# A change to a kernel

A Trainium2 kernel in raw Bass. Each change is traced through the code before it is run; then its result is given, and at the end why.

## The inputs

From the reference program:

~~~python
D_MODEL = 1024
BATCH = 1
SEQ = 2048
DEPTH = 1
D_MIX = D_MODEL
D_LRU = D_MIX // 2
D_HY = D_MIX - D_LRU
LRU_HEADS = 8
LRU_HEAD_DIM = D_LRU // LRU_HEADS
LRU_CONV = 4
LRU_C = 8.0
HY_ORDER = 2
HY_CONV = 3
HY_BANDS = 16
HY_EMB = 2 * HY_BANDS + 1
HY_FFN = 64
HY_FAST_DECAY_PCT = 0.3
HY_SLOW_DECAY_PCT = 1.5
HY_DECAY_TARGET = 1e-2
D_IN = 2 * D_LRU + (HY_ORDER + 1) * D_HY
N_GROUPS = 4
EXPERTS_PER_GROUP = 8
N_EXPERTS = N_GROUPS * EXPERTS_PER_GROUP
TOP_K = 2
D_EXPERT = D_MODEL // 2
MOE_BLOCK = 128
EPS = 1e-6
kernel_name = "hybrid_lru_hyena_hmoe_encoder"
~~~

The reference program's inputs, by name, type and shape:

~~~text
x: float32 [1, 2048, 1024]
norm_mix_g: float32 [1, 1024]
w_in: float32 [1, 1024, 2560]
lru_conv_w: float32 [1, 4, 512]
lru_conv_b: float32 [1, 512]
lru_wr_f: float32 [1, 8, 64, 64]
lru_br_f: float32 [1, 512]
lru_wi_f: float32 [1, 8, 64, 64]
lru_bi_f: float32 [1, 512]
lru_lambda_f: float32 [1, 512]
lru_wr_b: float32 [1, 8, 64, 64]
lru_br_b: float32 [1, 512]
lru_wi_b: float32 [1, 8, 64, 64]
lru_bi_b: float32 [1, 512]
lru_lambda_b: float32 [1, 512]
hy_conv_w: float32 [1, 3, 1536]
hy_conv_b: float32 [1, 1536]
hy_filt_w1: float32 [1, 33, 64]
hy_filt_b1: float32 [1, 64]
hy_filt_freq1: float32 [1, 64]
hy_filt_w2: float32 [1, 64, 64]
hy_filt_b2: float32 [1, 64]
hy_filt_freq2: float32 [1, 64]
hy_filt_w3: float32 [1, 64, 2048]
hy_skip: float32 [1, 2, 512]
grp_norm_lru_g: float32 [1, 512]
grp_norm_hy_g: float32 [1, 512]
w_out: float32 [1, 1024, 1024]
norm_ffn_g: float32 [1, 1024]
router_group_w: float32 [1, 1024, 4]
router_group_b: float32 [1, 4]
router_expert_w: float32 [1, 1024, 32]
router_expert_b: float32 [1, 32]
exp_w1: float32 [1, 32, 1024, 512]
exp_w3: float32 [1, 32, 1024, 512]
exp_w2: float32 [1, 32, 512, 1024]
norm_final_g: float32 [1024]
~~~

## The kernel

This version passes the check below. Parts that the changes do not touch are left out, as marked.

~~~python
import math
from contextlib import ExitStack
import numpy as np
import concourse.bass as bass
from concourse import mybir
from concourse.bass import ds
P = 128
SEQ, D = 2048, 1024
CH = 512
KC = D // P
CT = CH // P
NCHUNK = SEQ // 512
EPS = 1e-6
N = 2 * SEQ
R = 64
N1, N2 = P, N // P
HALF = N1 // 2
PAIRS = N2 // 2
NT = 16
N_GROUPS, PER_GROUP = 4, 8
N_EXP = N_GROUPS * PER_GROUP
D_EXP = 512
N_BLOCKS = SEQ * 2 // P + N_EXP
LEAD = 2
N_SLOTS = (LEAD + N_BLOCKS) * P
IDX_COLS = LEAD + N_BLOCKS + 2
F32, F16, I32 = mybir.dt.float32, mybir.dt.float16, mybir.dt.int32
# ... lines 28 to 31 left out
    def __init__(self, eng, sem, base=0):
        self.eng, self.sem, self.base, self.n = eng, sem, base, 0
# ... lines 34 to 37 left out
BASE = 16
# ... lines 39 to 55 left out
def in_place(nc, ctx, name, shape):
    offset = -(-nc.sbuf_base // 32) * 32
    low = ctx.enter_context(nc.sbuf_tensor(f"{name}_lo", shape, F32R))
    return low, nc.alloc_sbuf_tensor_at(f"{name}_raw", shape, F32, offset=offset)
def norm_and_filters(nc, dram, h_hi, h_lo, X, invn, ident, kst_out, marks):
    GROUPS = 4
# ... lines 62 to 65 left out
    with ExitStack() as ctx:
        sb = lambda name, shape, dt=F32: ctx.enter_context(nc.sbuf_tensor(name, shape, dt))
        sem = PhaseSemaphores(nc, ctx)
        feats_in, vec_in, w2_in, gain_in, ident_in, f_in = (sem(n, 0) for n in ("feats_in", "vec_in", "w2_in", "gain_in", "ident_in", "f_in"))
        x_in, dec_in = [sem(f"x_in{g}", 0) for g in range(GROUPS)], [sem(f"dec_in{s}", 0) for s in range(4)]
# ... lines 71 to 84 left out
        gain = sb("gain", [P, D])
# ... lines 86 to 97 left out
        pair = lambda name: ctx.enter_context(nc.psum_tensor(name, [P, 2, CH], F32))
        pk, pa = [pair("fk0"), pair("fk1")], [pair("fp0"), pair("fp1")]
        flat = [pk[n // 2][:, n % 2, :] for n in range(4)]
        junk = pa[1].rearrange("p a n -> p (a n)")
# ... lines 102 to 157 left out
        def _(pe):
# ... lines 159 to 177 left out
            def generate(j):
                if j >= 2:
                    pe.wait_ge(k_ready, j - 1)
                for o in range(2):
                    for h in range(2):
                        rows, out = slice(R * h, R * h + R), slice(R * (h ^ o), R * (h ^ o) + R)
# ... lines 184 to 216 left out
        def _(act):
            for g in range(GROUPS):
                act.dma_start(X[:, g * per:(g + 1) * per, :], x_t[:, g * per:(g + 1) * per, :]).then_inc(x_in[g], 16)
            def square(first, last):
                for i in range(first, last):
                    if i % per == 0:
                        act.wait_ge(x_in[i // per], 16)
                    if i:
                        act.wait_ge(squares, i)
                    act.activation(junk, X[:, i, :], ACT.Square, accum_out=ssq[:, i:i + 1]).then_inc(squares, 1)
            def root(n):
# ... lines 228 to 330 left out
Q_CONV_W, Q_CONV_B, Q_BR, Q_BI, Q_LAM = 0, 4, (5, 7), (6, 8), (9, 10)
Q_HW, Q_HB, Q_GA, N_Q = 11, 20, 23, 25
Q_EXP = (25, 26)
def project_and_lru(nc, dram, h_hi, h_lo, invn, ident, ps, kst_out, marks):
    with ExitStack() as ctx:
        sb = lambda name, shape, dt=F32: ctx.enter_context(nc.sbuf_tensor(name, shape, dt))
        sem = PhaseSemaphores(nc, ctx)
# ... lines 338 to 341 left out
        exp_ready, tanh_ready, sqrt_ready, scanned, y_ready, y_out = (
# ... lines 343 to 358 left out
        I, Q = [spread_out.rearrange("p b l g n -> p (b l g n)"), hc[:, 1, :]], tst.rearrange("p t n -> p (t n)")
# ... lines 360 to 378 left out
        after = lambda f, n=3: 4 * f + n + 1
# ... lines 380 to 387 left out
        marks.update(weighed=weighed, xraw=xraw, WG=WG, fs=fs, mm_done=mm_done, evac=evac, tr_evac=tr_evac, xc_ready=xc_ready, sa_out=sa_out,
                     gates_done=after(gate_place[CT - 1] + 3), projected=after(place["g", CT - 1]),
                     last_chunk=lambda n: after(place["g", CT - 1], n))
        block = yield
        @block.sync
        def _(sp):
# ... lines 394 to 401 left out
            def store_y(c):
                sp.wait_ge(y_ready, c + 1)
                sp.dma_start(dram["YT"][:, :, c, :].rearrange("t p n -> p t n"), Q.rearrange("p (t n) -> p t n", n=P)).then_inc(y_out, 16)
            rows = [("lru_conv_w", Q_CONV_W), ("lru_conv_b", Q_CONV_B), ("lru_br_f", 5), ("lru_bi_f", 6),
# ... lines 406 to 449 left out
        def _(pe):
            def project(j):
                f, s = place[TILES[j]], j % 2
                pe.wait_ge(w_low, j + 1)
                for n in range(NCHUNK):
                    at_least(pe, evac, after(f - 1, n))
                    out = pj[n].rearrange("p (t q) -> p t q", q=P)
                    for k in range(KC):
                        cols = slice(k * P, k * P + P)
                        hi, lo = h_hi[:, 4 * n:4 * n + 4, cols], h_lo[:, 4 * n:4 * n + 4, cols]
# ... lines 460 to 475 left out
            def gate_quarters(c):
                pe.wait_ge(xc_ready, c + 1)
                pe.wait_ge(wg_in, 16 * 8 * (c + 1))
                for kind in range(2):
                    for n in range(NCHUNK):
# ... lines 481 to 483 left out
                        for d in range(2):
                            for h in range(2):
                                rows, out = halves[h], halves[h ^ d]
# ... lines 487 to 631 left out
        def _(dve):
# ... lines 633 to 676 left out
            def gate_result(c):
                by_row = lambda a: a.rearrange("p (n q) -> p n q", n=HALF)
                for n in range(NCHUNK):
                    rows = slice(n * HALF // NCHUNK, (n + 1) * HALF // NCHUNK)
# ... lines 681 to 743 left out
def conv(nc, dram, h_at, ps, kst_out, marks):
    with ExitStack() as ctx:
        sb = lambda name, shape, dt=F32: ctx.enter_context(nc.sbuf_tensor(name, shape, dt))
        sem = PhaseSemaphores(nc, ctx)
# ... lines 748 to 758 left out
        at = lambda name, shape, offset, dt=F32: nc.alloc_sbuf_tensor_at(name, shape, dt, offset=offset)
# ... lines 760 to 858 left out
        def _(pe):
# ... lines 860 to 883 left out
            def inverse(n):
# ... lines 885 to 936 left out
        def _(act):
# ... lines 938 to 948 left out
            def high(k):
                if k % 2 == 0:
                    act.wait_ge(wo_in[k // 2], 16)
                act.activation(w_hi[:, k, :], w_raw[:, k, :], ACT.Copy, scale=gAB[:, k // 4, k % 4:k % 4 + 1]).then_inc(w_high, 1)
# ... lines 953 to 962 left out
            for l in range(NT):
# ... lines 964 to 967 left out
                act.activation(spread_out[:, c % 3, l % 2 * 2, :], (pz, *pk)[l % 3][:, 0, :], ACT.Copy).then_inc(a_act, 1)
# ... lines 969 to 982 left out
        def _(dve):
# ... lines 984 to 1000 left out
            def low(k):
                dve.wait_ge(w_high, k + 1)
                dve.scalar_tensor_tensor(out=w_lo[:, k, :], in0=w_raw[:, k, :], scalar=gAB[:, k // 4, k % 4:k % 4 + 1], in1=w_hi[:, k, :].bitcast(F32),
                                         op0=ALU.mult, op1=ALU.subtract).then_inc(w_low, 1)
# ... lines 1005 to 1038 left out
    B, Inv = np.zeros((HALF, 2, N2, 2, N2)), np.zeros((HALF, 2, N2, 2, N2))
# ... lines 1040 to 1072 left out
def output_projection(nc, dram, ident, marks):
    NL = N_GROUPS + N_EXP
    with ExitStack() as ctx:
        sb = lambda name, shape, dt=F32: ctx.enter_context(nc.sbuf_tensor(name, shape, dt))
        sem = PhaseSemaphores(nc, ctx)
        stage_in, gate_in = [sem(f"stage5_in{s}", 0) for s in range(3)], [sem(f"gate5_in{s}", 0) for s in range(2)]
        y_in, x_in = [sem(f"y_in{s}", 0) for s in range(4)], [sem(f"x5_in{s}", 0) for s in range(2)]
# ... lines 1080 to 1089 left out
        LG, tables, next_phase = yield sem
# ... lines 1091 to 1093 left out
        X2 = sb("X2", [P, 4, D])
        rw, both = sb("rw", [P, KC, R]), sb("both", [P, NL])
        rb = sb("rb", [P, NL])
        gain = sb("gain_ffn", [P, D])
# ... lines 1098 to 1104 left out
        junk = sb("junk5", [P, D])
        st = sb("st5", [P, 2, 12])
        bank = lambda name: ctx.enter_context(nc.psum_tensor(name, [P, 512], F32))
# ... lines 1108 to 1115 left out
        def at_least(eng, s, count):
            if count > 0:
                eng.wait_ge(s, count)
        @block.sync
        def _(sp):
# ... lines 1121 to 1130 left out
            def load_x(t):
                at_least(sp, x2_ready, 2 * t - 2)
                for g in range(2):
                    sp.dma_start(xt[HALF * g:HALF * g + HALF, t % 2, :], x_t[t, g]).then_inc(x_in[t % 2], 16)
# ... lines 1135 to 1165 left out
            sp.wait_ge(table_in, 16 * len(tables))
        @block.gpsimd
        def _(pool):
            def order_quarters(t):
                pool.wait_ge(h_ready, t + 1)
                at_least(pool, h_out, 16 * t)
                pool.tensor_copy(h_quarters[:, :, :, :], h[:, t % 2, :].rearrange("p (q a k) -> p q k a", q=4, k=KC)).then_inc(quartered, 1)
# ... lines 1173 to 1185 left out
        def _(pe):
            def collect(t):
                pe.wait_ge(stage_in[t // 2 % 3], 16 * (t // 6) + 16)
                at_least(pe, zb_split, t)
                for g in range(2):
                    rows = slice(g * HALF, g * HALF + HALF)
# ... lines 1192 to 1212 left out
            def logits(n, tiles=slice(0, 2)):
# ... lines 1214 to 1217 left out
                for k in range(KC):
                    rows = slice(k % 2 * R, k % 2 * R + R)
# ... lines 1220 to 1266 left out
        def _(act):
            def first_half(t):
# ... lines 1269 to 1271 left out
                act.activation(sq[:, s, :], yt[:, t % 4, :], ACT.Square).then_inc(sq_ready, 1)
                at_least(act, projB, 2 * t - 2)
                act.activation(y_hi[:, s, 0, :], yt[:, t % 4, :], ACT.Copy).then_inc(ya_round, 1)
            def second_half(t):
# ... lines 1276 to 1280 left out
                act.activation(junk[:, 0:CH], z[:, s, :], ACT.Square, accum_out=st[:, s, 8:9]).then_inc(z_squared, 1)
                act.wait_ge(z_turned, t + 1)
                act.activation(y_hi[:, s, 1, :], pz[:, :], ACT.Copy).then_inc(zb_round, 1)
            def turned(t):
                for b in range(2):
                    act.wait_ge(tr, 2 * t + b + 1)
                    at_least(act, lg_mm, t // 2)
                    act.activation(hT[:, 4 * b:4 * b + 4, t % 2, :], by_k(pt[b]), ACT.Copy).then_inc(hT_ready, 1)
                act.wait_ge(quartered, t + 1)
                act.dma_start(dram["H2"][t * P:t * P + P, :], h_quarters.rearrange("p q k a -> p (q k a)")).then_inc(h_out, 16)
            def copy_logits(n):
                act.wait_ge(lg_mm, n + 1 + n // (NT // 2 - 1))
                at_least(act, folded, n)
                act.activation(lgS[:, :], lgT, ACT.Copy).then_inc(lg_copied, 1)
            first_half(0)
            second_half(0)
            for t in range(NT):
                s, q = t % 2, t % 4
                act.wait_ge(ms_inv, t + 1)
                act.activation(st[:, s, 4:6], st[:, s, 2:4], ACT.Sqrt).then_inc(rms_ready, 1)
# ... lines 1301 to 1308 left out
                act.dma_start(dram["X2"][t], X2[:, q, :]).then_inc(x2_out[q], 16)
                at_least(act, s2_ready, t)
                act.wait_ge(z_squared, min(t + 2, NT))
                act.activation(junk[:, :], X2[:, q, :], ACT.Square, accum_out=st[:, s, 9:10]).then_inc(s2_ready, 1)
                act.wait_ge(ms2_inv, t + 1)
                act.activation(st[:, s, 7:8], st[:, s, 6:7], ACT.Sqrt).then_inc(rs2, 1)
# ... lines 1315 to 1320 left out
        def _(dve):
            def add_bias(n):
                dve.wait_ge(folded, n + 1)
                dve.tensor_tensor(LG[:, 2 * n:2 * n + 2, :], pl, rb[:, :].unsqueeze(1).broadcast_to([P, 2, NL]), ALU.add).then_inc(lg_ready, 1)
# ... lines 1325 to 1331 left out
            def split_a(t):
# ... lines 1333 to 1335 left out
                dve.tensor_tensor(y_lo[:, s, 0, :], yt[:, t % 4, :], y_hi[:, s, 0, :].bitcast(F32), ALU.subtract).then_inc(ya_split, 1)
            def split_b(t):
                s = t % 2
                dve.wait_ge(zb_round, t + 1)
                dve.tensor_tensor(y_lo[:, s, 1, :], pz[:, :], y_hi[:, s, 1, :].bitcast(F32), ALU.subtract).then_inc(zb_split, 1)
# ... lines 1341 to 1343 left out
            for t in range(NT):
# ... lines 1345 to 1349 left out
                dve.tensor_scalar(st[:, s, 0:1], psq[:, 0:1], 1.0 / CH, EPS, ALU.mult, ALU.add).then_inc(ms, 1)
                dve.wait_ge(ms, t + 1)
                dve.reciprocal(st[:, s, 2:4], st[:, s, 0:2]).then_inc(ms_inv, 1)
# ... lines 1353 to 1355 left out
                dve.wait_ge(x_in[s], 32 * (t // 2) + 32)
# ... lines 1357 to 1377 left out
                dve.tensor_scalar(st[:, s, 10:11], st[:, s, 9:10], 1.0 / D, EPS, ALU.mult, ALU.add).then_inc(ms2, 1)
                dve.wait_ge(ms2, t + 1)
                dve.reciprocal(st[:, s, 6:7], st[:, s, 10:11]).then_inc(ms2_inv, 1)
# ... lines 1381 to 1385 left out
                dve.scalar_tensor_tensor(out=h[:, s, :], in0=X2[:, q, :], scalar=st[:, s, 7:8],
                                         in1=gain[:, :], op0=ALU.mult, op1=ALU.mult).then_inc(h_ready, 1)
            add_bias(NT // 2 - 1)
        yield
def route(nc, marks):
    NL = N_GROUPS + N_EXP
    FAR = 99.0
    with ExitStack() as ctx:
        sem = PhaseSemaphores(nc, ctx)
        steps, e_ready, exp_done, M_ready, counted = (sem(n) for n in ("r_steps", "e_ready", "exp_done", "M_ready", "counted"))
        place_ready, idx_mm, hit = sem("place_ready"), sem("idx_mm"), sem("hit")
        row_ready, col_ready, weight_mm = sem("row_ready"), sem("col_ready"), sem("weight_mm")
# ... lines 1398 to 1404 stand in the diff
            cursor[where] = offset + math.prod(shape[1:]) * (2 if dt == F16 else 4)
            return nc.alloc_sbuf_tensor_at(name, shape, dt, offset=offset)
        tri, ones, pos8, thr, tok, line, again, pad, quarter = (tables[n] for n in ("tri", "ones", "pos8", "thr", "tok", "line", "again", "pad", "quarter"))
        hit16, row16, col16 = (put("wy", n, [P, 2, NT, width], F16) for n, width in (("hit16", IDX_COLS), ("row16", P), ("col16", IDX_COLS)))
        row, col = put("wy", "row", [P, 2, NT, P], F32R), put("wy", "col", [P, 2, NT, 2, IDX_COLS], F32R)
        gates, g_hi, g_lo, slots = put("wy", "gates", [P, 2, NT]), put("wy", "g_hi", [P, 2, NT], F32R), put("wy", "g_lo", [P, 2, NT], F32R), put("wy", "slots", [P, 2, NT], I32)
        sb = lambda name, shape, dt=F32: put("xg", name, shape, dt)
        blank, token, pick = sb("blank", [P, IDX_COLS]), sb("token", [P, IDX_COLS], F16), sb("pick", [P, 4, 4, P // 4], F16)
# ... lines 1413 to 1418 left out
        M = [sb(f"M{i}", [P, NT, N_GROUPS, PER_GROUP]) for i in range(2)]
        Ms, tri16, ones16 = sb("Ms", [P, N_EXP, NT], F16), sb("tri16", [P, P], F16), sb("ones16", [P, P], F16)
        base, total = sb("base", [P, N_EXP * NT]), sb("total", [P, N_EXP])
        over = sb("over", [P, N_EXP, NT - 1])
        nb, cum = sb("nb", [P, N_EXP]), sb("cum", [P, N_EXP])
# ... lines 1424 to 1429 stand in the diff
        block = yield
        @block.gpsimd
        def _(pool):
            by_quarter = ident[:, :].rearrange("p (j b) -> p j b", j=4)
# ... lines 1434 to 1462 left out
        def _(act):
            act.activation(tri16[:, :], tri[:, :], ACT.Copy).then_inc(tables_ready, 1)
            act.activation(ones16[:, :], ones[:, :], ACT.Copy).then_inc(tables_ready, 1)
# ... lines 1466 to 1469 left out
            for c in range(2):
                act.wait_ge(hit, BASE + 2 * c + 2)
                act.activation(row[:, c, :, :], row16[:, c, :, :], ACT.Copy).then_inc(row_ready, 1)
        @block.vector
        def _(dve):
# ... lines 1475 to 1487 left out
            dve.tensor_tensor(e4[:, :, :], lg, over_last(m4[:, :], 4), ALU.subtract).then_inc(e_ready, 1)
# ... lines 1489 to 1493 left out
            dve.tensor_tensor(ex[:, :], m2[:, :], m1[:, :], ALU.subtract).then_inc(e_ready, 1)
# ... lines 1495 to 1529 left out
            for c in range(2):
                dve.tensor_tensor(hit16[:, c, :, :], across(line[:, 0:IDX_COLS], IDX_COLS), over_last(place[:, 0, c, :], IDX_COLS), ALU.is_equal).then_inc(hit, 1)
                dve.tensor_tensor(row16[:, c, :, :], across(line[:, :], P), over_last(place[:, 1, c, :], P), ALU.is_equal).then_inc(hit, 1)
                dve.wait_ge(hit, BASE + 2 * c + 2)
                dve.tensor_tensor(col16[:, c, :, :], hit16[:, c, :, :], over_last(tok[:, :], IDX_COLS), ALU.mult).then_inc(place_ready, 1)
            step(dve.tensor_copy(g_hi[:, :, :], gates[:, :, :]))
            step(dve.tensor_tensor(g_lo[:, :, :], gates[:, :, :], g_hi[:, :, :].bitcast(F32), ALU.subtract))
            def weigh(c, parts=(0, 1)):
                for part in parts:
                    g = (g_hi, g_lo)[part]
                    dve.tensor_tensor(col[:, c, :, part, :], hit16[:, c, :, :], over_last(g[:, c, :].bitcast(F32), IDX_COLS), ALU.mult).then_inc(col_ready, 1)
            weigh(0, (0,))
            dve.wait_ge(idx_mm, BASE + 1)
            dve.tensor_scalar(token[:, :], pr[:, 0:IDX_COLS], 1.0, 1.0, ALU.max, ALU.subtract).then_inc(token_ready, 1)
            step(dve.tensor_scalar(blank[:, :], pr[:, 0:IDX_COLS], 0.0, pad[:, 0:1], ALU.is_equal, ALU.mult))
            dve.scalar_tensor_tensor(out=spot[:, :], in0=pr[:, 0:IDX_COLS], scalar=-1.0, in1=blank[:, :], op0=ALU.add, op1=ALU.add).then_inc(idx_set, 1)
            dve.wait_ge(picked, BASE + 1)
# ... lines 1547 to 1552 stand in the diff
                dve.tensor_tensor(weight[:, :], weight[:, :], pw[:, IDX_COLS:2 * IDX_COLS], ALU.add).then_inc(weight_set, 1)
            marks["set_weight"] = set_weight
        yield
def experts(nc, dram, ident, marks):
    with ExitStack() as ctx:
        sb = lambda name, shape, dt=F32: ctx.enter_context(nc.sbuf_tensor(name, shape, dt))
        sem = PhaseSemaphores(nc, ctx)
        FT = D_EXP // P
        SLABS = KC + FT
# ... lines 1562 to 1576 stand in the diff
        marks["wh_at"] = -(-nc.sbuf_base // 32) * 32
        wh = [sb("wh_hi", [P, KC, D], F32R), sb("wh_lo", [P, KC, D], F32R)]
        marks["wy_at"] = nc.sbuf_base
# ... lines 1580 to 1591 stand in the diff
        py = [bank("pyy0"), bank("pyy1")]
        marks["banks"] = p1, p3, bank("pidx"), bank("pweights"), bank("pquarter")
        marks["ident"] = ident
        x_turned = xT.rearrange("p (j k b) -> p k j b", j=4, k=KC)
        by_part = lambda w, j: w[:, j:j + 2, :].rearrange("p t (c f) -> p c t f", c=2)
        by_j = lambda x: x.rearrange("p k (j b) -> p k j b", j=4)
        def per_block(eng, name, body, following=None, on=lambda e, r: None):
            B = eng.alloc_register(f"block_{name}")
            eng.reg_mov(B, 0)
            def blocks_of(e, r):
                n = eng.value_load(nblk[0:1, 0, ds(e, 1)], min_val=1, max_val=NT)
                with eng.Fori(0, n):
                    body(e, eng.snap(B))
                    on(e, r)
                    eng.reg_add(B, B, 1)
            with eng.Fori(0, N_EXP // 2 - (1 if following else 0)) as e2:
                for r in range(2):
                    blocks_of(e2 * 2 + r, r)
                    if following:
                        following(e2 * 2 + r + 1, eng.snap(B), 1 - r)
            if following:
                blocks_of(N_EXP - 2, 0)
                following(N_EXP - 1, eng.snap(B), 1)
                blocks_of(N_EXP - 1, 1)
            return eng.snap(B)
        def clear_results(dve):
            dve.memset(py[0][:, :], 0.0)
            dve.memset(py[1][:, :], 0.0).then_inc(y_done, 1)
        marks["clear_results"] = clear_results
        block = yield
        @block.sync
        def _(sp):
            with sp.Fori(0, N_EXP) as e:
                for pair in range(PAIRS):
                    if pair < D_PAIRS:
                        sp.wait_ge(lowered, BASE + (e - 1) * D_PAIRS + pair + 1)
                    else:
                        sp.wait_ge(lowered_last, BASE + e)
                    j = 2 * pair
                    if pair < H_PAIRS:
                        for c, name in enumerate(("exp_w1", "exp_w3")):
                            src = dram[name].rearrange("o e (p k) f -> p (o e) k f", p=P)[:, ds(e, 1), j:j + 2]
                            sp.dma_start(slabs[:, pair, c], src.rearrange("p a k f -> p (a k) f")).then_inc(raw_in[pair], 16)
                    else:
                        for k in (j - KC, j - KC + 1):
                            src = dram["exp_w2"].rearrange("o e (k p) f -> p (o e) k f", p=P)[:, ds(e, 1), k]
                            sp.dma_start(raw[:, KC + k, :], src.rearrange("p a f -> p (a f)")).then_inc(raw_in[pair], 16)
        @block.gpsimd
        def _(pool):
            def gather_first():
                for j in range(4):
                    pool.indirect_dma_start(out=xg[:, j, :], out_offset=None, in_=quarter_rows,
                                            in_offset=bass.IndirectOffsetOnAxis(ap=idx[:, j, LEAD:LEAD + 1], axis=0)).then_inc(xg_in, 16)
            def gather(B):
                pool.tensor_copy(cur[:, :], idx[:, :, ds(B + LEAD, 1)].rearrange("p j a -> p (j a)")).then_inc(idx_ready, 1)
                pool.wait_ge(idx_ready, BASE + B)
                pool.sem_inc(pool_passed, 1)
                for j in range(4):
                    pool.indirect_dma_start(out=xg[:, j, :], out_offset=None, in_=quarter_rows,
                                            in_offset=bass.IndirectOffsetOnAxis(ap=cur[:, j:j + 1], axis=0)).then_inc(xg_in, 16)
            def gather_after(B):
                pool.wait_ge(trx, BASE + B + 1)
                pool.wait_ge(xg_in, B * 64 + 64)
                gather(B + 1)
            def scatter(B):
                pool.wait_ge(y_evac, BASE + B + 1)
                pool.tensor_copy(cur_spot[:, :], spot[:, ds(B, 1)]).then_inc(spot_ready, 1)
                pool.wait_ge(spot_ready, BASE + B + 1)
                pool.sem_inc(pool_passed, 1)
                pool.indirect_dma_start(out=rows, out_offset=bass.IndirectOffsetOnAxis(ap=cur_spot[:, :], axis=0),
                                        in_=yb[:, :], in_offset=None, compute_op=ALU.add).then_inc(y_out, 16)
            def split_last(e, B, r):
                pool.wait_ge(rounded, BASE + e * PAIRS + PAIRS)
                hi, lo = (v[:, r * FT + 2:r * FT + 4, :] for v in wy)
                pool.tensor_tensor(lo, raw[:, SLABS - 2:SLABS, :], hi.bitcast(F32), ALU.subtract).then_inc(lowered_last, 1)
            def added(B):
                pool.wait_ge(y_out, B * 16 + 16)
                pool.sem_inc(y_added, 1)
            rows = dram["X2"].rearrange("t p d -> (t p) d")
            quarter_rows = dram["H2"].rearrange("t (q d) -> (t q) d", q=4)
            pool.wait_ge(marks["idx_set"], BASE + 2)
            gather_first()
            gather_after(0)
            split_last(0, 0, 0)
            def body(e, B):
                scatter(B)
# ... lines 1678 to 1689 stand in the diff
            pe.reg_mov(e1, 0)
            pe.reg_mov(place1, 0)
            def products(acc, hi, lo, k, whi, wlo, n):
                for i, (x, w) in enumerate(((hi, whi), (hi, wlo), (lo, whi))):
                    mm = pe.matmul(acc[:, :], x[:, k, :], w, start=(k == 0 and i == 0), stop=(k == n - 1 and i == 2))
# ... lines 1695 to 1699 left out
            def y(B):
                e, place = pe.snap(e1), pe.snap(place1)
                pe.wait_ge(alo_ready, BASE + B + 1)
                pe.wait_ge(y_evac, BASE + B + 1)
                for k in range(FT):
                    if k == 0:
                        pe.wait_ge(lowered, BASE + e * D_PAIRS + D_PAIRS)
                    elif k == 2:
                        pe.wait_ge(lowered_last, BASE + e + 1)
# ... lines 1709 to 1714 left out
            def body(e, B):
                pe.wait_ge(a_ready, BASE + B + 1)
                for k in range(KC):
                    if k % 4 == 0:
                        pe.wait_ge(xlo_ready, BASE + B * 2 + k // 4 + 1)
                    if k % 2 == 0:
                        pe.wait_ge(lowered, BASE + e * D_PAIRS + k // 2 + 1)
                    for acc, cols in ((p1, slice(0, D_EXP)), (p3, slice(D_EXP, 2 * D_EXP))):
                        mm = products(acc, x_hi, x_lo, k, wh[0][:, k, cols], wh[1][:, k, cols], KC)
                    mm.then_inc(used, 1)
# ... lines 1725 to 1732 left out
        def _(act):
            def split_x(B):
                act.wait_ge(trx, BASE + B + 1)
                for h in range(2):
                    some = slice(4 * h, 4 * h + 4)
                    act.activation(by_j(x_hi[:, some, :]), x_turned[:, some], ACT.Copy).then_inc(xhi_ready, 1)
# ... lines 1739 to 1749 stand in the diff
                    j = 2 * pair
                    act.wait_ge(raw_in[pair], BASE + (e + 1) * 32)
                    if pair < H_PAIRS:
                        act.wait_ge(used, BASE + B * KC + j + 2 - KC)
                        act.activation(by_part(wh[0], j), slabs[:, pair], ACT.Copy).then_inc(rounded, 1)
                    else:
                        act.wait_ge(y_done, BASE + B + 1)
                        act.activation(wy[0][:, r * FT + j - KC:r * FT + j - KC + 2, :], raw[:, j:j + 2, :], ACT.Copy).then_inc(rounded, 1)
            split_w(0, 0, 0, range(H_PAIRS))
# ... lines 1759 to 1765 stand in the diff
            def body(e, B):
                split_a(B)
                store_y(B)
                act.wait_ge(used, BASE + B * KC + KC)
                act.wait_ge(a_ready, BASE + B + 1)
                act.activation(s1[:, :], p1[:, :], ACT.Silu).then_inc(s_ready, 1)
# ... lines 1772 to 1780 stand in the diff
                for h in range(2):
                    some = slice(4 * h, 4 * h + 4)
                    dve.wait_ge(xhi_ready, BASE + B * 2 + h + 1)
                    dve.tensor_tensor(by_j(x_lo[:, some, :]), x_turned[:, some], by_j(x_hi[:, some, :]).bitcast(F32), ALU.subtract).then_inc(xlo_ready, 1)
            def turn(B):
                dve.wait_ge(xg_in, B * 64 + 64)
                dve.wait_ge(xhi_ready, BASE + B * 2)
                dve.wait_ge(xlo_ready, BASE + B * 2)
                dve.transpose(xT[:, :], xg.rearrange("p j d -> p (j d)")).then_inc(trx, 1)
                dve.wait_ge(trx, BASE + B + 1)
            def split_a(B):
                dve.wait_ge(ahi_ready, BASE + B + 1)
                dve.tensor_tensor(a_lo[:, :, :], pta.rearrange("p (k n) -> p k n", k=FT), a_hi[:, :, :].bitcast(F32), ALU.subtract).then_inc(alo_ready, 1)
            def split_w(e, B, r, some=range(D_PAIRS)):
                for pair in some:
                    j = 2 * pair
                    dve.wait_ge(rounded, BASE + e * PAIRS + pair + 1)
                    if pair < H_PAIRS:
                        dve.tensor_tensor(by_part(wh[1], j), slabs[:, pair], by_part(wh[0], j).bitcast(F32), ALU.subtract).then_inc(lowered, 1)
                    else:
                        hi, lo = (v[:, r * FT + j - KC:r * FT + j - KC + 2, :] for v in wy)
                        dve.tensor_tensor(lo, raw[:, j:j + 2, :], hi.bitcast(F32), ALU.subtract).then_inc(lowered, 1)
            dve.memset(a[:, :], 0.0).then_inc(a_ready, 1)
            split_w(0, 0, 0, range(2))
            turn(0)
            split_x(0)
            split_w(0, 0, 0, range(2, H_PAIRS))
            marks["set_weight"]()
            split_w(0, 0, 0, range(H_PAIRS, D_PAIRS))
            def body(e, B):
# ... lines 1811 to 1815 left out
                split_x(B + 1)
            split_a(per_block(dve, "dve", body, split_w))
        yield
def final_norm(nc, dram, marks):
    with ExitStack() as ctx:
# ... lines 1821 to 1836 stand in the diff
                    sp.dma_start(gain[:, :], dram["norm_final_g"].partition_broadcast(P)).then_inc(gain_in, 16)
            for t in range(NT):
                sp.wait_ge(o_ready, t + 1)
                for g in range(2):
                    sp.dma_start(out_t[t, g], x[HALF * g:HALF * g + HALF, t, :]).then_inc(o_out, 16)
            sp.wait_ge(o_out, 32 * NT)
# ... lines 1843 to 1858 stand in the diff
                dve.wait_ge(squared, t + 1)
                dve.tensor_scalar(st[:, t, 1:2], st[:, t, 0:1], 1.0 / D, EPS, ALU.mult, ALU.add).then_inc(mean, 1)
# ... lines 1861 to 1874 stand in the diff
    return dict(tri=np.triu(np.ones((P, P), np.float32), 1), ones=np.ones((P, P), np.float32),
                pos8=np.broadcast_to(np.arange(8, dtype=np.float32) - 99, (P, 8)).copy(),
                thr=np.broadcast_to(P * np.arange(1, NT, dtype=np.float32), (P, NT - 1)).copy(),
                tok=(tau[None] * P + p[:, None] + 1).astype(np.float32), pad=(SEQ + 1 + p[:, None]).astype(np.float32), quarter=(p[:, None] // 32).astype(np.float32), line=np.broadcast_to(np.arange(P, dtype=np.float32), (P, P)).copy(),
                again=np.broadcast_to(np.tile((tau > 0).astype(np.float32), N_EXP), (P, N_EXP * NT)).copy())
def build(nc, dram):
    for name, shape, dt in (("L", [2, P, NT, CH], F32), ("YT", [NT, P, CT, P], F32), ("KA", [2, P, N2, CH], F32), ("SA", [2, P, N2, CH], F32), ("SI", [2, P, N2, CH], F32),
                            ("H2", [SEQ, D], F32), ("X2", [NT + 1, P, D], F32)):
        dram[name] = nc.dram_tensor(f"scratch_{name}", shape, dt, kind="Internal").ap()
    with ExitStack() as ctx:
        sb = lambda stack, name, shape, dt=F32: stack.enter_context(nc.sbuf_tensor(name, shape, dt))
# ... lines 1886 to 1889 left out
        marks = {"pool_dma": [carried(n, 0) for n in ("pt_swapped", "xc_exchanged", "exchanged")]}
        with ExitStack() as phase:
# ... lines 1892 to 1903 left out
            filters.send((project_sem, convolve_sem))
# ... lines 1905 to 1911 left out
            convolve.send(output_sem)
            with nc.Block() as block:
                project.send(block)
                convolve.send(block)
            next(convolve, None)
            next(project, None)
        weight, spot = sb(ctx, "weight", [P, IDX_COLS]), sb(ctx, "spot", [P, IDX_COLS], I32)
        nblk = sb(ctx, "nblk", [P, 2, N_EXP], I32)
        xt_at = -(-nc.sbuf_base // 32) * 32
        LG = sb(ctx, "LG", [P, NT, N_GROUPS + N_EXP])
# ... lines 1922 to 1936 stand in the diff
            expert.send(block)
            final.send(block)
        for p in (final, expert, routing):
            next(p, None)
_INS = ["x", "norm_mix_g", "w_in", "lru_conv_w", "lru_conv_b", "lru_wr_f", "lru_br_f", "lru_wi_f", "lru_bi_f", "lru_lambda_f",
# ... lines 1942 to 1945 left out
def kernel(**inputs):
# ... lines 1947 to 1951 left out
    arrays, dram = {}, {}
    tables = {**transform_tables(), **routing_tables()}
# ... lines 1954 to 1956 left out
        dram[name] = nc.dram_tensor(f"in_{name}_dram", a.shape, _mybir.dt.from_np(a.dtype), kind="ExternalInput").ap()
# ... lines 1958 to 1961 left out
~~~

## The check

Each version is built for the chip and then run in the instruction-level simulator with its race detector on. The run must end, and the outputs must be finite and agree with the reference within bounds. A version can fail by a data race, a semaphore race, a deadlock, NaN or inf, wrong values, a read of memory that it has not written, or a refusal by the build. The simulator fills memory that was never written with NaN and refuses most reads of bytes that still belong to an earlier tile. The race detector takes semaphore waits and drains, with what follows from them, as order. Queue order serves between TensorE's matmuls and transposes, except in the row-tile case below; on another engine it does not order a compute instruction's write after an earlier compute instruction's read, whatever the distance. It also counts as data races, when nothing orders them, two engines on one PSUM bank and 32-partition quadrant, reads included; two matmuls from different row tiles of one tiling mode into one bank and quadrant; and two Pool instructions in which different Q7 cores both read or both write the same 16 partitions, the cores being counted from each operand's start partition. A wait on an engine's compute instruction covers its earlier compute instructions. Most reads of SBUF or PSUM bytes last written under another tensor's name are refused, padding included.

## Change 1, to the kernel above

~~~diff
--- before.py
+++ after.py
@@ -1398,7 +1398,7 @@
         idx_set, weight_set = sem("idx_set"), sem("weight_set")
         token_ready, picked, tables_ready, pick_ready = sem("token_ready"), sem("picked"), sem("tables_ready"), sem("pick_ready")
         marks.update(idx_set=idx_set, weight_mm=weight_mm, weight_set=weight_set)
-        LG, weight, idx, spot, nblk, tables = yield sem
+        LG, weight, idx, spot, nblk, tables, late_row, late_out = yield sem
         cursor = dict(wy=marks["wy_at"], xg=marks["xg_at"])
         def put(where, name, shape, dt=F32):
             offset = -(-cursor[where] // 32) * 32
@@ -1424,6 +1424,7 @@
         pos = sb("pos", [P, NT, N_EXP])
         sl = sb("sl", [P, 2, NT])
         ex, one1 = sb("ex", [P, NT]), sb("one1", [P, NT])
+        late_tile = put("wy", "late_tile", [P, IDX_COLS], I32)
         assert cursor["wy"] <= marks["wy_end"] and cursor["xg"] <= marks["xg_end"]
         pp, pt, pr, pw, pq = marks["banks"]
         ident = marks["ident"]
@@ -1547,6 +1548,10 @@
             dve.tensor_scalar(idx.rearrange("p j n -> p (j n)"), pq[:, 0:4 * IDX_COLS], quarter[:, 0:1], None, ALU.add).then_inc(idx_set, 1)
             weigh(0, (1,))
             weigh(1)
+            step(dve.tensor_scalar(late_row[:, :], spot[:, :], SEQ - 1, None, ALU.min))
+            step(dve.tensor_scalar(late_out[:, :], late_row[:, :], HALF - 1, 5, ALU.bitwise_and, ALU.logical_shift_left))
+            step(dve.tensor_scalar(late_tile[:, :], late_row[:, :], 6, None, ALU.arith_shift_right))
+            dve.tensor_tensor(late_out[:, :], late_out[:, :], late_tile[:, :], ALU.add).then_inc(weight_set, 1)
             def set_weight():
                 dve.wait_ge(weight_mm, BASE + 1)
                 step(dve.tensor_copy(weight[:, :], pw[:, 0:IDX_COLS]))
@@ -1562,15 +1567,17 @@
         PAIRS, H_PAIRS = SLABS // 2, KC // 2
         raw_in = [sem(f"raw_in{r}") for r in range(PAIRS)]
         pool_passed, act_passed = sem("pool_passed"), sem("act_passed")
-        xg_in, y_out, all_added = sem("xg_in", 0), sem("ye_out", 0), sem("all_added", 0)
-        marks["all_added"] = all_added
+        xg_in, y_out, mostly_added = sem("xg_in", 0), sem("ye_out", 0), sem("mostly_added", 0)
+        marks["mostly_added"] = mostly_added
         rounded, lowered, lowered_last, used = sem("w_rnd"), sem("w_low"), sem("w_low_last"), sem("w_used")
         D_PAIRS = PAIRS - 1
         spot_ready, y_added = sem("spot_ready"), sem("y_added")
+        late_ready, late_in, late_stored = sem("late_ready"), [sem(f"late_in{i}", 0) for i in range(2)], sem("late_stored", 0)
+        marks["late_in"] = late_in
         idx_ready, trx, xhi_ready, xlo_ready = sem("idx_ready"), sem("trx"), sem("xhi_ready"), sem("xlo_ready")
         s_ready, a_ready, tra, ahi_ready, alo_ready, y_done, y_evac = (
             sem(n) for n in ("s_ready", "a_ready", "tra", "ahi_ready", "alo_ready", "y_done", "y_evac"))
-        nblk, idx, spot, weight, xT = yield sem
+        nblk, idx, spot, weight, xT, late_row, late_out = yield sem
         marks["raw_at"] = -(-nc.sbuf_base // 32) * 32
         raw = sb("w_raw", [P, SLABS, D])
         slabs = raw.rearrange("p s d -> p (s d)").rearrange("p (r c t f) -> p r c t f", c=2, t=2, f=D_EXP)
@@ -1580,12 +1587,14 @@
         wy = [sb("wy_hi", [P, 2 * FT, D], F32R), sb("wy_lo", [P, 2 * FT, D], F32R)]
         marks["wy_end"] = nc.sbuf_base
         cur, cur_spot = sb("curidx", [P, 4], I32), sb("curspot", [P, 1], I32)
+        cur_late = sb("curlate", [P, 2, 3], I32)
         marks["xg_at"] = nc.sbuf_base
         xg = sb("xg", [P, 4, D // 4])
+        x_hi_at = -(-nc.sbuf_base // 32) * 32
         x_hi, x_lo = sb("x_hi", [P, KC, P], F32R), sb("x_lo", [P, KC, P], F32R)
         s1, a = sb("s1", [P, D_EXP]), sb("a", [P, D_EXP])
         a_hi, a_lo = sb("a_hi", [P, FT, P], F32R), sb("a_lo", [P, FT, P], F32R)
-        yb = sb("yb", [P, D])
+        yb, yb_last = sb("yb", [P, D]), nc.alloc_sbuf_tensor_at("yb_last", [P, D], F32, offset=x_hi_at)
         marks["xg_end"] = nc.sbuf_base
         bank = lambda name: ctx.enter_context(nc.psum_tensor(name, [P, 512], F32))
         p1, p3, pta = bank("p1"), bank("p3"), bank("pta")
@@ -1678,12 +1687,33 @@
                 gather_after(B + 1)
                 added(B)
             B = per_block(pool, "pool", body, split_last)
-            for last in range(2):
-                scatter(B + last)
-                added(B + last)
-            pool.sem_inc(all_added, 1)
+            pool.wait_ge(used, BASE + B * KC)
+            pool.sem_inc(mostly_added, 1)
             pool.wait_ge(xg_in, B * 64 + 128)
             pool.sem_inc(pool_passed, 1)
+            pool.wait_ge(marks["weight_set"], BASE + 2)
+            for last in range(2):
+                for i, rows_of in enumerate((late_row, late_out, spot)):
+                    pool.tensor_copy(cur_late[:, last, i:i + 1], rows_of[:, ds(B + last, 1)]).then_inc(late_ready, 1)
+            for t in range(NT):
+                pool.wait_ge(marks["x_in"][t], 16)
+            pool.wait_ge(late_ready, BASE + 6)
+            for last, y in enumerate((yb, yb_last)):
+                pool.wait_ge(y_evac, BASE + B + last + 1)
+                pool.sem_inc(pool_passed, 1)
+                pool.indirect_dma_start(out=rows, out_offset=bass.IndirectOffsetOnAxis(ap=cur_late[:, last, 2:3], axis=0),
+                                        in_=y[:, :], in_offset=None, compute_op=ALU.add).then_inc(y_out, 16)
+            pool.wait_ge(y_out, B * 16 + 32)
+            pool.sem_inc(pool_passed, 1)
+            for last in range(2):
+                pool.indirect_dma_start(out=marks["x_late"][:, last, :], out_offset=None, in_=rows,
+                                        in_offset=bass.IndirectOffsetOnAxis(ap=cur_late[:, last, 0:1], axis=0)).then_inc(late_in[last], 16)
+            pool.wait_ge(marks["o_out"], 32 * NT)
+            for last in range(2):
+                pool.wait_ge(marks["late_normed"], last + 1)
+                pool.indirect_dma_start(out=dram["out"].rearrange("o t d -> (o t) d"), out_offset=bass.IndirectOffsetOnAxis(ap=cur_late[:, last, 1:2], axis=0),
+                                        in_=marks["x_late"][:, last, :], in_offset=None).then_inc(late_stored, 16)
+            pool.wait_ge(late_stored, 32)
         @block.tensor
         def _(pe):
             e1, place1 = pe.alloc_register("expert1"), pe.alloc_register("place1")
@@ -1739,11 +1769,14 @@
             def split_a(B):
                 act.wait_ge(tra, BASE + B + 1)
                 act.activation(a_hi[:, :, :], pta.rearrange("p (k n) -> p k n", k=FT), ACT.Copy).then_inc(ahi_ready, 1)
-            def store_y(B):
+            def store_y(B, out=yb):
                 act.wait_ge(y_done, BASE + B + 1)
-                act.wait_ge(y_added, BASE + B)
+                if out is yb:
+                    act.wait_ge(y_added, BASE + B)
+                else:
+                    act.wait_ge(xlo_ready, BASE + B * 2)
                 for c in range(2):
-                    copy = act.activation(yb[:, c * 512:(c + 1) * 512], py[c][:, :], ACT.Copy, scale=weight[:, ds(B, 1)])
+                    copy = act.activation(out[:, c * 512:(c + 1) * 512], py[c][:, :], ACT.Copy, scale=weight[:, ds(B, 1)])
                 copy.then_inc(y_evac, 1)
             def split_w(e, B, r, some=range(PAIRS)):
                 for pair in some:
@@ -1759,7 +1792,7 @@
             split_x(0)
             act.wait_ge(marks["weight_mm"], BASE + 1)
             split_w(0, 0, 0, range(H_PAIRS, PAIRS))
-            act.wait_ge(marks["weight_set"], BASE + 1)
+            act.wait_ge(marks["weight_set"], BASE + 2)
             act.wait_ge(a_ready, BASE + 1)
             act.activation(s1[:, 0:1], a[:, 0:1], ACT.Silu).then_inc(act_passed, 1)
             act.wait_ge(act_passed, BASE + 1)
@@ -1772,9 +1805,8 @@
                 split_x(B + 1)
             B = per_block(act, "act", body, split_w)
             split_a(B)
-            for last in range(2):
-                store_y(B + last)
-            act.sem_inc(act_passed, 1)
+            store_y(B)
+            marks["store_last"] = lambda: store_y(B + 1, yb_last)
         @block.vector
         def _(dve):
             def split_x(B):
@@ -1821,16 +1853,20 @@
         sem = PhaseSemaphores(nc, ctx)
         gain_in, o_out = sem("gain8_in", 0), sem("o_out", 0)
         x_in = [sem(f"x8_in{t}", 0) for t in range(NT)]
-        squared, mean, inverse, root, o_ready = (sem(n, 0) for n in ("f_squared", "f_mean", "f_inverse", "f_root", "f_out"))
+        squared, mean, inverse, root, o_ready, late_normed = (sem(n, 0) for n in ("f_squared", "f_mean", "f_inverse", "f_root", "f_out", "late_normed"))
+        marks.update(x_in=x_in, o_out=o_out, late_normed=late_normed)
         yield sem
         at = lambda name, shape, offset: nc.alloc_sbuf_tensor_at(name, shape, F32, offset=offset)
         x, junk = at("xfin", [P, NT, D], marks["wh_at"]), at("junk8", [P, 2, D], marks["raw_at"])
-        gain, st = at("gain_fin", [P, D], marks["raw_at"] + 8 * D), at("st8", [P, NT, 4], marks["raw_at"] + 12 * D)
+        gain, st = at("gain_fin", [P, D], marks["raw_at"] + 8 * D), at("st8", [P, NT + 2, 4], marks["raw_at"] + 12 * D)
+        marks["x_late"] = x_late = at("x_late", [P, 2, D], marks["raw_at"] + 16 * D)
+        tile = lambda t: x[:, t, :] if t < NT else x_late[:, t - NT, :]
         out_t = dram["out"].rearrange("o (n l g) d -> l g n (o d)", g=2, l=NT)
+        STORE = 5
         block = yield
         @block.sync
         def _(sp):
-            sp.wait_ge(marks["all_added"], 1)
+            sp.wait_ge(marks["mostly_added"], 1)
             for t in range(NT):
                 sp.dma_start(x[:, t, :], dram["X2"][t]).then_inc(x_in[t], 16)
                 if t == 0:
@@ -1843,16 +1879,20 @@
         @block.scalar
         def _(act):
             def square(t):
-                act.wait_ge(x_in[t], 16)
+                act.wait_ge(x_in[t] if t < NT else marks["late_in"][t - NT], 16)
                 if t >= 2:
                     act.wait_ge(squared, t - 1)
-                act.activation(junk[:, t % 2, :], x[:, t, :], ACT.Square, accum_out=st[:, t, 0:1]).then_inc(squared, 1)
+                act.activation(junk[:, t % 2, :], tile(t), ACT.Square, accum_out=st[:, t, 0:1]).then_inc(squared, 1)
             square(0)
-            for t in range(NT):
-                if t + 1 < NT:
+            for t in range(NT + 2):
+                if t == STORE:
+                    marks["store_last"]()
+                if t + 1 < NT + 2 and t + 1 != NT:
                     square(t + 1)
                 act.wait_ge(inverse, t + 1)
                 act.activation(st[:, t, 3:4], st[:, t, 2:3], ACT.Sqrt).then_inc(root, 1)
+                if t + 1 == NT:
+                    square(NT)
         @block.vector
         def _(dve):
             def invert(t):
@@ -1861,14 +1901,16 @@
                 dve.wait_ge(mean, t + 1)
                 dve.reciprocal(st[:, t, 2:3], st[:, t, 1:2]).then_inc(inverse, 1)
             invert(0)
-            for t in range(NT):
-                if t + 1 < NT:
+            for t in range(NT + 2):
+                if t + 1 < NT + 2 and t + 1 != NT:
                     invert(t + 1)
                 dve.wait_ge(root, t + 1)
                 if t == 0:
                     dve.wait_ge(gain_in, 16)
-                dve.scalar_tensor_tensor(out=x[:, t, :], in0=x[:, t, :], scalar=st[:, t, 3:4], in1=gain[:, :],
-                                         op0=ALU.mult, op1=ALU.mult).then_inc(o_ready, 1)
+                dve.scalar_tensor_tensor(out=tile(t), in0=tile(t), scalar=st[:, t, 3:4], in1=gain[:, :],
+                                         op0=ALU.mult, op1=ALU.mult).then_inc(o_ready if t < NT else late_normed, 1)
+                if t + 1 == NT:
+                    invert(NT)
         yield
 def routing_tables():
     tau, p = np.arange(NT), np.arange(P)
@@ -1922,15 +1964,16 @@
         tables = {name: sb(ctx, f"{name}_table", list(dram[name].shape)) for name in ("tri", "ones", "pos8", "thr", "tok", "quarter", "line", "again", "pad")}
         xT = nc.alloc_sbuf_tensor_at("xT", [P, D], F32, offset=xt_at)
         idx = nc.alloc_sbuf_tensor_at("idx", [P, 4, IDX_COLS], I32, offset=xt_at + 4 * D)
-        assert xt_at + 4 * D + 16 * IDX_COLS <= nc.sbuf_base - 32
+        late_row, late_out = (nc.alloc_sbuf_tensor_at(n, [P, IDX_COLS], I32, offset=xt_at + 4 * D + -(-16 * IDX_COLS // 32) * 32 + i * -(-4 * IDX_COLS // 32) * 32) for i, n in enumerate(("late_row", "late_out")))
+        assert xt_at + 4 * D + 24 * IDX_COLS + 96 <= nc.sbuf_base
         routing, expert, final = route(nc, marks), experts(nc, dram, ident, marks), final_norm(nc, dram, marks)
         last_sems = [next(p) for p in (routing, expert, final)]
         output.send((LG, tables, last_sems))
         with nc.Block() as block:
             output.send(block)
         next(output, None)
-        expert.send((nblk, idx, spot, weight, xT))
-        routing.send((LG, weight, idx, spot, nblk, tables))
+        expert.send((nblk, idx, spot, weight, xT, late_row, late_out))
+        routing.send((LG, weight, idx, spot, nblk, tables, late_row, late_out))
         next(final)
         with nc.Block() as block:
             routing.send(block)
~~~

### Trace

1. The hunks, in order.
- Route receives `late_row` and `late_out`, and puts `late_tile` in the wy area.
- DVE adds four integer operations after `weigh(1)`; the fourth increments `weight_set`.
- Experts replaces `all_added` with `mostly_added`, adds `late_ready`, `late_in[2]`, `late_stored`, `cur_late`, and `yb_last` over `x_hi`.
- Pool's tail loses the two `scatter`/`added` pairs. It gains two accumulating scatters, two gathers into `x_late` and two scatters into `out`.
- ACT's last `store_y` moves into final norm at `STORE = 5`; the `weight_set` wait becomes `BASE + 2`.
- Final norm gains two late tiles, and `x_late` lies over raw.
- Build places `late_row` and `late_out` after `idx`, with a new assert.

2. Space and aliasing. N_BLOCKS = 32 + 32 = 64, so IDX_COLS = 68. From `xt_at`, idx occupies 4096 to 5184, `late_row` 5184 to 5456, and `late_out` 5472 to 5744. LG takes 2304 bytes. The tables then end at 2816, 3328, 3360, 3420, 3488, 3492, 4032 (line), 6080 (again) and 6084 (pad). The assert needs 4096 + 1632 + 96 = 5824, which is at most 6084. The new names overlie only `again`, as idx does. The readers of `again` are left out.

3. Does ACT's early write of `wy` hit `late_tile`, which `weight_mm` does not cover? The printed wy puts end at hit16 4352, row16 12544, col16 16896, row 33280, col 50688 and the small ones 51200. `late_tile` is at 51200, which is row 4.5 of `wy_lo` (32768 + 4 * 4096 = 49152). ACT's first write is rows 0 to 3 of `wy_hi`. Row 4 of `wy_lo` belongs to r = 1 and is written by DVE after later waits in `set_weight`. This closes on the byte ranges.

4. Index arithmetic. `out_t` sends tile l, partition g*64+n to row n*32 + l*2 + g. For r = l*128 + g*64 + n, `(r & 63) << 5` gives n*32 and `r >> 6` gives 2l+g, so the sum is right. A blank slot has spot SEQ + p, clamped to 2047. It copies the finished row 2047 once all additions are in, so duplicates carry equal values. Integers below 2^24 are exact in the `min`.

5. DVE reads `spot` in the first new step. Its writer increments `idx_set`, and no printed DVE wait names it afterwards. `picked` is waited on, but its producer is left out. Several DVE instructions stand between. The Trainium skill's VectorE page says a semaphore or one intervening DVE operation removes the measured stale read. This is a weaker suspicion and stays open.

6. `weight_set`. The new final operation brings it to BASE + 1, and `set_weight` brings it to BASE + 2. ACT and Pool both wait for BASE + 2, and both increments are DVE's, in sequence. No different order can meet that wait.

7. Start of final norm. With T blocks run, Pool waits for `used >= BASE + T*8`, so every w1/w3 matmul is over. `x` is 16 * 4096 = 65536 bytes, exactly the two `wh` tensors. The scatter of each body has been waited for by `added`. Thus the sync loads of X2 are ordered after the earlier additions. The late additions wait for all sixteen `x_in[t] >= 16`, so the loads precede them.

8. `x_late` takes bytes 16384 to 24576 of raw, slabs 4 and 5. Their rounding and lowering precede the matmuls counted by `used`. Pool's last slabs begin at 40960. `st8` grows to 18*4*4 = 288 bytes from 12288, which stays clear of 16384.

9. `yb_last` takes 4096 bytes of `x_hi`. The call is `store_y(T+1, yb_last)`, which waits for `xlo_ready >= BASE + 2(T+1)`. DVE splits x for blocks 0 to T, giving exactly 2(T+1) increments. PE's reads are covered by ACT's `used` waits. This closes.

10. Deadlock? ACT at t = 5 stores the last y, which needs PE's `y_done` and no late Pool action. Pool needs all the loads and then `y_evac` at T+2. At t = 15 ACT finishes `root` before `square(16)`; DVE finishes tile 15 before `invert(16)`. `o_out` reaches 512 without a late tile. Pool then stores tiles 16 and 17. The chain moves.

11. The two late additions. Previously each went through `scatter` then `added`, and `added` has `pool.wait_ge(y_out, B * 16 + 16)` before the next scatter. Now the loop issues `indirect_dma_start(out=rows, ..., compute_op=ALU.add).then_inc(y_out, 16)` twice. Between them are only `pool.wait_ge(y_evac, BASE + B + last + 1)` and a `sem_inc`. The `y_out >= T*16 + 32` wait comes after both.

12. Does `y_evac` at T+2 imply that addition one has landed? That increment comes from ACT's `store_last`. It waits for `y_done` and `xlo_ready`, and with `out is yb` false it skips `y_added`. The second buffer removes the dependence on the first scatter. PE's last y needs `y_evac` at T+1, not the scatter. Nothing orders DMA one's writes before DMA two's read-modify-write.

13. Do the destinations overlap? Columns T and T+1 are the last two blocks. Each expert runs at least one block (`min_val=1`), so they are experts 30 and 31, or both expert 31. With 30 and 31, one token may have chosen both, since they share a group. Blank slots also overlap: partition p in both blocks targets SEQ + p. A partly filled pair gives common rows. The Trainium skill's DMA page says that two DMAs through one queue are not ordered, and that an accumulate beside another access of the same bytes can lose an addition; the earlier semaphore must be waited for.

14. The stores to `out` have the same form. `late_stored` is waited at 32 only after both. Blank slots of both blocks write row 2047, and a shared token writes its row twice. `late_normed` at 2 does not depend on store one. The values agree, but two writes to the same DRAM bytes remain unordered.

15. Weighing. Loads, reuse of `x_hi` and raw, index arithmetic and progress all close. The pair of accumulating scatters lost the `y_out` wait between them, and their target rows overlap through padding. That race is met before the unordered `out` stores. The open read of `spot` would be of the same class. The forecast is a data race on DRAM; the remaining doubt is how the detector treats indirect DMAs from one queue.

Verdict before the run: it fails with a data race (chance of passing: 40 in 100).

### Result

The version failed with a data race.

~~~text
RaceCondition: Single-core race (core 0)
READ(spot) without proper synchronization with prior op WRITE(spot) which is DVE instruction #673, but this READ is only synchronized with DVE instructions through #672.
Prior Instruction I-9915 : DVE TensorScalarPtr wait:S[r_steps]>=65 out=[dt.int32@spot_set:[[68, 128], [1, 68]]] in=[dt.float32@pidx_set:[[512, 128], [1, 68]], -1, dt.float32@blank_9658_set:[[68, 128], [1, 68]]] op0=AluOpType.add reverse0=False op1=AluOpType.add reverse1=False apply_transpose=False is_tensor_scalar_addr=False is_scalar_tensor_tensor=True is_tensor_tensor_scan=False negate_second_output=False  update:S[idx_set]++1
Current Instruction I-9921 : DVE TensorScalarPtr out=[dt.int32@late_row_6936_set:[[68, 128], [1, 68]]] in=[dt.int32@spot_set:[[68, 128], [1, 68]], 2047] op0=AluOpType.min reverse0=False op1=AluOpType.bypass reverse1=False apply_transpose=False is_tensor_scalar_addr=False is_scalar_tensor_tensor=False is_tensor_tensor_scan=False negate_second_output=False  update:S[r_steps]++1
~~~

## Trying a fix

Step 5 found this read: DVE reads `spot` for `late_row`, covered only through #672, while its writer is #673 with `idx_set`. DVE needs `idx_set` at BASE + 2, the count Pool uses. Steps 11 to 14 found the same omission between the Pool scatters, mended with waits on `y_out` and `late_stored`.

~~~diff
--- before.py
+++ after.py
@@ -1549,4 +1549,5 @@
             weigh(0, (1,))
             weigh(1)
+            dve.wait_ge(idx_set, BASE + 2)
             step(dve.tensor_scalar(late_row[:, :], spot[:, :], SEQ - 1, None, ALU.min))
             step(dve.tensor_scalar(late_out[:, :], late_row[:, :], HALF - 1, 5, ALU.bitwise_and, ALU.logical_shift_left))
@@ -1704,6 +1705,6 @@
                 pool.indirect_dma_start(out=rows, out_offset=bass.IndirectOffsetOnAxis(ap=cur_late[:, last, 2:3], axis=0),
                                         in_=y[:, :], in_offset=None, compute_op=ALU.add).then_inc(y_out, 16)
-            pool.wait_ge(y_out, B * 16 + 32)
-            pool.sem_inc(pool_passed, 1)
+                pool.wait_ge(y_out, B * 16 + 16 * last + 16)
+                pool.sem_inc(pool_passed, 1)
             for last in range(2):
                 pool.indirect_dma_start(out=marks["x_late"][:, last, :], out_offset=None, in_=rows,
@@ -1714,5 +1715,5 @@
                 pool.indirect_dma_start(out=dram["out"].rearrange("o t d -> (o t) d"), out_offset=bass.IndirectOffsetOnAxis(ap=cur_late[:, last, 1:2], axis=0),
                                         in_=marks["x_late"][:, last, :], in_offset=None).then_inc(late_stored, 16)
-            pool.wait_ge(late_stored, 32)
+                pool.wait_ge(late_stored, 16 * last + 16)
         @block.tensor
         def _(pe):
~~~

Both `idx_set` increments precede the new DVE wait, so it orders the read without deadlock. Pool now waits for 16 more after each addition and for 16, then 32, after each store; each count includes only issued DMAs. Neither ACT's last `store_y` nor `late_normed` needs a later scatter. No space changes. The remaining risk is a hidden race in the late tiles, or an overlay whose earlier readers are left out. Chance of passing: 76 in 100.

The patched version passed the check.

The run confirms that the patched version passes the check; it was not run on a chip. The `idx_set` wait cures the reported race. `BASE + 1` would already reach the write of `spot`; `BASE + 2` also waits for the `idx` write. The Pool waits give up the overlap of the two additions and of the two stores. No run tested those hunks alone, so the need for them under the check is not proven.

## Why change 1 failed

The deciding rule comes from the check: semaphore waits and drains, with what follows from them, give order, and DVE queue order alone does not. Before the change no printed DVE line read `spot`; Pool, which does, first waits for `idx_set` at `BASE + 2`.

On a chip this pair would likely not be harmed. The Trainium skill's VectorE page reports that one intervening DVE operation removed the measured stale reads, and four stand here. The same page says that AWS's compiler still wants a semaphore for a same-engine read-after-write.

The trace in hindsight. The forecast of a data race was right, but its main cause was not the pair reported. Steps 11 to 13 decided it, on the two accumulating scatters. Step 15's forecast of "a data race on DRAM" named the wrong memory: `spot` is an SBUF tensor, and both accesses are DVE's.

Step 5 named the true pair, then called it "a weaker suspicion", judging by the chip page and not by the check's rule.

The scatter pair and the `out` stores of steps 11 to 14 were never reported. The patched version lacks both hazards, since each of these transfers is followed by its own `y_out` or `late_stored` wait. Whether the checker would report them stays open. Step 13's shared token rests on left-out routing lines; the padding rows do not.

To carry over. When a change adds a DVE read of a buffer that DVE wrote earlier, find a drain between the two, or a wait that reaches, directly or through another engine's waits, that writer's own increment or one of a later DVE compute instruction. Under this check, intervening DVE operations give no order, even where the chip page measured them as enough.
